# A change to a kernel

A Trainium2 kernel in Tile for eight cores. Each change is traced through the code before it is run; then its result is given, and at the end why.

## The inputs

From the reference program:

~~~python
D_MODEL = 1024
BATCH = 1
SEQ = 512
DEPTH = 2
N_MIXERS = 2
HEAD_DIM = 64
N_MIX_HEADS = 12
N_MEM_HEADS = 4
MEM_LEN = 256
D_MIX = N_MIX_HEADS * HEAD_DIM
D_MEM = N_MEM_HEADS * HEAD_DIM
D_CAT = D_MIX + D_MEM
D_FF = -(-8 * D_MODEL // (3 * 256)) * 256
N_REL_BUCKETS = 32
REL_MAX_EXACT = 16
REL_MAX_DIST = 2048
Q_BLOCK = 128
NSA_KV_HEADS = 2
NSA_GROUP = N_MIX_HEADS // NSA_KV_HEADS
CMP_LEN = 32
CMP_STRIDE = 16
CMP_HIDDEN = 256
SEL_BLOCK = 64
N_SEL = 16
WINDOW = 512
N_BRANCH = 3
FORCE_BONUS = 1e4
NSA_IN = D_MIX + 6 * NSA_KV_HEADS * HEAD_DIM + N_MIX_HEADS * N_BRANCH + D_MEM
Q_LORA = 256
KV_LORA = 128
IDX_HEADS = 8
IDX_DIM = 64
DSA_TOPK = 256
DSA_IN = Q_LORA + KV_LORA + IDX_DIM + IDX_HEADS + D_MEM
N_NSA_LAYERS = (DEPTH + 1) // 2
N_DSA_LAYERS = DEPTH // 2
NEG = -1e30
EPS = 1e-6
kernel_name = 'hybrid_nsa_dsa_memory_trunk'
~~~

The reference program's inputs, by name, type and shape, before any split over the cores:

~~~text
x: bfloat16 [1, 512, 1024]
mem: bfloat16 [1, 256, 1024]
rel_bias: bfloat16 [32, 12]
norm_mix: bfloat16 [2, 1024]
norm_ffn: bfloat16 [2, 1024]
norm_mem: bfloat16 [2, 1024]
w_mem_kv: bfloat16 [2, 1024, 512]
w_out: bfloat16 [2, 1024, 1024]
ffn_gate: bfloat16 [2, 1024, 2816]
ffn_up: bfloat16 [2, 1024, 2816]
ffn_down: bfloat16 [2, 2816, 1024]
nsa_w_in: bfloat16 [1, 1024, 1828]
nsa_gate_b: bfloat16 [1, 36]
nsa_cmp_pos_k: bfloat16 [1, 32, 64]
nsa_cmp_pos_v: bfloat16 [1, 32, 64]
nsa_cmp_k_w1: bfloat16 [1, 2048, 256]
nsa_cmp_k_b1: bfloat16 [1, 256]
nsa_cmp_k_w2: bfloat16 [1, 256, 64]
nsa_cmp_k_b2: bfloat16 [1, 64]
nsa_cmp_v_w1: bfloat16 [1, 2048, 256]
nsa_cmp_v_b1: bfloat16 [1, 256]
nsa_cmp_v_w2: bfloat16 [1, 256, 64]
nsa_cmp_v_b2: bfloat16 [1, 64]
dsa_w_in: bfloat16 [1, 1024, 712]
dsa_q_norm: bfloat16 [1, 256]
dsa_kv_norm: bfloat16 [1, 128]
dsa_w_q_up: bfloat16 [1, 256, 768]
dsa_w_uk: bfloat16 [1, 128, 12, 64]
dsa_w_uv: bfloat16 [1, 128, 12, 64]
dsa_w_q_idx: bfloat16 [1, 256, 512]
dsa_kidx_norm: bfloat16 [1, 64]
norm_final: bfloat16 [1024]
~~~

## The kernel

This version passes the check below. Parts that the changes do not touch are left out, as marked.

~~~python
import math
import ml_dtypes
import numpy as np
import concourse.bass as bass
from concourse import mybir
F32 = mybir.dt.float32
I32 = mybir.dt.int32
F32R = mybir.dt.float32r
BF = mybir.dt.bfloat16
H16 = mybir.dt.float16
AF = mybir.ActivationFunctionType
ALU = mybir.AluOpType
AX = mybir.AxisListType
NEG = -1e30
EPS = 1e-6
ALL = ("core_a", "core_b", "hbm")
GROUPS = [list(range(8))]
PITCH = 1280
def input_shard_spec():
    return {
        "w_mem_kv": (None, None, ALL),
        "ffn_gate": (None, None, ALL),
# ... lines 23 to 31 left out
def rel_bucket(n):
    if n < 16:
        return n
    v = np.float32(np.log(np.float32(n) / np.float32(16))) / np.float32(math.log(2048 / 16)) * np.float32(16)
    return min(16 + int(v), 31)
def constants():
    c = np.zeros((128, 1056), np.float32)
# ... lines 39 to 47 left out
    tie = np.tile(-np.arange(512, dtype=np.float32) * np.float32(1e-30), (32, 1))
    return c.astype(ml_dtypes.bfloat16), tie
def kernel(tc, ins, outs):
# ... lines 51 to 56 left out
    scr = nc.dram_tensor("bias_scratch", [13, PITCH], BF, kind="Internal")
    import contextlib
    es = contextlib.ExitStack()
    with es:
# ... lines 61 to 63 left out
        def S(name, shape, dt=H16, tag=None):
            return sb.tile(shape, dt, name=name, tag=tag or name)
        def W(tag, shape, dt=H16, bufs=2, share=None):
            return wk.tile(shape, dt, name=tag, tag=share or tag, bufs=bufs)
        def WA(nm, shape, dt=H16):
            return wk.tile(shape, dt, name=nm, tag="WA", bufs=4)
        def WB(nm, shape, dt=H16):
            return wk.tile(shape, dt, name=nm, tag="WB", bufs=3)
        def P(tag, bufs):
            return ps.tile([128, 512], F32, name="ps" + tag, tag=tag, bufs=bufs)
        def PS_():
            return P("S", 3)
        def PF():
            return P("F", 2)
        def PT():
            return P("T", 2)
        def PM():
            return P("M", 1)
        es.enter_context(tc.manual_schedule())
        pid = nc.sync.partition_id()
        def after(load, ins):
            tc.add_manual_dep(load.ins, ins.ins.name, mybir.DependencyInfo(mybir.DependencyClass.Sync, mybir.DependencyReason.DATA), reason="pace loads")
# ... lines 86 to 98 left out
        for n, nm in enumerate(("norm_mix", "norm_mem", "norm_ffn", "norm_final")):
            for l in (0, 1):
                nidx[(nm, l if n < 3 else None)] = 16 * n
                if l and n < 3:
                    nidx[(nm, 1)] += 8
        def load_norm(eng, n, nm):
            src = ins[nm].rearrange("l (k p) -> (l k) p", p=128) if n < 3 else ins[nm].rearrange("(k p) -> k p", p=128)
            eng.dma_start(out=rows[16 * n:16 * n + src.shape[0], :], in_=src)
        cst = S("cst", [128, 1056], BF)
        xo = S("xo", [64, 1024], BF)
        win = sb.tile([128, 8, 1828], BF, name="win", tag="win")
        wsrc = ins["nsa_w_in"][0].rearrange("(k p) n -> p k n", p=128)
        early = sb.tile([128, 8192], BF, name="early", tag="yrecv")
# ... lines 112 to 119 left out
        B = S("B", [128, 2, 3, 512], BF)
# ... lines 121 to 142 left out
        def load_bias(h):
            ts = []
            for T in range(3):
                nk = 256 * (h + 1)
                src = bass.AP(scr, 4 * T * PITCH + 511 - 256 * h, [[PITCH, 4], [-1, 32], [1, nk]])
                ts.append(nc.sync.dma_start(out=B[:, h, T, 0:nk], in_=src))
            return ts[0]
        def loads_b():
            nc.sync.dma_start(out=scr[:, bass.ds(pid * 32, 1024)], in_=gtab[:])
            nc.sync.dma_start(out=win[:, :, 0:384], in_=wsrc[:, :, 0:384])
            nc.sync.dma_start(out=win[:, :, 384:768], in_=wsrc[:, :, 384:768])
            load_bias(0)
# ... lines 155 to 167 left out
        def load_wout(l):
            t = sb.tile([128, 8, 1024], BF, name="wout%d" % l, tag="wout")
            src = ins["w_out"][l].rearrange("(k p) n -> p k n", p=128)
            def piece(a):
                return lambda: nc.sync.dma_start(out=t[:, 2 * a:2 * a + 2, :], in_=src[:, 2 * a:2 * a + 2, :])
            return t, [piece(a) for a in range(4)]
        def load_ffn(l):
            g = sb.tile([128, 8, 352], BF, name="wg%d" % l, tag="wg")
            u = sb.tile([128, 8, 352], BF, name="wu%d" % l, tag="wu")
            d = sb.tile([128, 3, 1024], BF, name="wd%d" % l, tag="wd")
            return (g, u, d), [
                lambda: nc.sync.dma_start(out=g[:], in_=ins["ffn_gate"][l].rearrange("(k p) n -> p k n", p=128)),
                lambda: nc.sync.dma_start(out=u[:], in_=ins["ffn_up"][l].rearrange("(k p) n -> p k n", p=128)),
                lambda: nc.sync.dma_start(out=d[:, 0:2, :], in_=ins["ffn_down"][l, 0:256, :].rearrange("(k p) n -> p k n", p=128)),
                lambda: nc.sync.dma_start(out=d[0:96, 2, :], in_=ins["ffn_down"][l, 256:352, :]),
            ]
# ... lines 184 to 199 left out
        def load_vecs2():
            p = PM()
            pe.matmul(p[:, 0:24], lhsT=rows[32:56, :], rhs=ident[32:56, 32:56], start=True, stop=True)
            dve.tensor_copy(vecs[:, 32:56], p[:, 0:24])
            pool.tensor_tensor(scmask[:, 0], tie[32:64, 0:256], cm[32:64, :], op=ALU.add)
            pool.tensor_copy(scmask[:, 1], tie[32:64, 0:256])
            pool.tensor_tensor(scmask[:, 2], tie[32:64, 256:512], cm[32:64, :], op=ALU.add)
        def warm(n, bank=PM, src=None):
            p = bank()
            for _ in range(n):
                pe.matmul(p[:], lhsT=(src or cst)[:, 0:128], rhs=(src or cst)[:, 0:512], start=True, stop=True)
        def exchange(dst, src, **kw):
            with tc.collective(replica_groups=GROUPS, shared_outs=[dst], sems=1) as cc:
                inc = cc.remote_dma_broadcast_einops(dst, src, remote_sem=cc.sems[0], **kw)
                cc.wait_inc(cc.sems[0], inc, acquire=[dst])
        def exchanges(parts):
            with tc.collective(replica_groups=GROUPS, shared_outs=[p[0] for p in parts], sems=len(parts)) as cc:
                incs = []
                for n, (dst, src, kw, produce) in enumerate(parts):
                    produce()
                    incs.append(cc.remote_dma_broadcast_einops(dst, src, remote_sem=cc.sems[n], **kw))
                for n, (dst, src, kw, produce) in enumerate(parts):
                    cc.wait_inc(cc.sems[n], incs[n], acquire=[dst])
        def bc(ap2, n):
            return ap2.unsqueeze(2).to_broadcast([ap2.shape[0], ap2.shape[1], n])
# ... lines 225 to 227 left out
            c = -0.703952253
            a = W("nw_a", [128, 128], F32, bufs=3)[0:parts, 0:n]
            dve.tensor_scalar(y.bitcast(I32), v.bitcast(I32), -0.5, float(0x5F1FFFF9), op0=ALU.mult, op1=ALU.add)
            yield
            dve.tensor_tensor(a, y, y, op=ALU.mult)
            yield
            dve.tensor_tensor(a, a, v, op=ALU.mult)
            yield
            dve.scalar_tensor_tensor(y, in0=a, scalar=-2.38924456, in1=y, op0=ALU.add, op1=ALU.mult)
            yield
            dve.tensor_tensor(a, y, y, op=ALU.mult)
            yield
            dve.scalar_tensor_tensor(a, in0=a, scalar=-0.5 * c ** 3, in1=v, op0=ALU.mult, op1=ALU.mult)
            yield
            dve.scalar_tensor_tensor(y, in0=a, scalar=1.5 * c, in1=y, op0=ALU.add, op1=ALU.mult)
        def rsqrt_newton(y, v):
            for _ in newton_steps(y, v):
                pass
        def run(tasks, fillers=(), oldest=False):
            tasks = [(a, g) for a, g in tasks]
            fillers = [(a, g) for a, g in fillers]
            rnd = 0
            while tasks or fillers:
                live = [t for t in tasks if t[0] <= rnd]
                for t in (live if oldest else live[::-1]) or [None]:
                    if t and next(t[1], tasks) is tasks:
                        tasks.remove(t)
                    for f in [f for f in fillers if f[0] <= rnd]:
                        if next(f[1], fillers) is fillers:
                            fillers.remove(f)
                rnd += 1
        def rstd_of(ss_ap, n, dim, parts=128):
            t = W("rs_t", [128, 64], F32)
            dve.tensor_scalar(t[0:parts, 0:n], ss_ap, 1.0 / dim, EPS, op0=ALU.mult, op1=ALU.add)
            r = W("rs_r", [128, 64], F32)
            rsqrt_newton(r[0:parts, 0:n], t[0:parts, 0:n])
            return r
        def norm_begin(gkey, bank):
            return {"g": nidx[gkey], "sq": WA("sq", [128, 8, 64], F32R), "hg": WB("hg", [128, 8, 64], F32), "p": bank()}
        def norm_part(nm, h_sb, c0, c1):
            act.activation(nm["sq"][:, c0:c1], h_sb[:, c0:c1], AF.Square)
            pool.tensor_tensor(nm["hg"][:, c0:c1], h_sb[:, c0:c1], bc(vecs[:, nm["g"] + c0:nm["g"] + c1], 64), op=ALU.mult)
            for k in range(c0, c1):
                pe.matmul(nm["p"][:, 0:64], lhsT=ones_r[:], rhs=nm["sq"][:, k, :], start=(k == 0), stop=(k == 7))
        def norm_rstd(nm):
            r = rstd_of(nm["p"][:, 0:64], 64, 1024)
            return lambda n: r[:].unsqueeze(1).to_broadcast([128, n, 64])
        def split(src, hi, lo, scale=1.0):
            act.mul(hi, src, scale)
            if len(src.shape) == 4:
                for h in range(src.shape[1]):
                    dve.scalar_tensor_tensor(lo[:, h], in0=src[:, h], scalar=scale, in1=hi[:, h], op0=ALU.mult, op1=ALU.subtract)
            else:
                dve.scalar_tensor_tensor(lo, in0=src, scalar=scale, in1=hi, op0=ALU.mult, op1=ALU.subtract)
        def nat(every, n):
            return every[:, :, n, :].rearrange("p r (h i) -> p h r i", h=2)
        W0 = {}
        rmem0 = S("rmem0", [128, 8, 256], F32)
        rmem1 = S("rmem1", [128, 8, 192], F32)
        rk0 = rmem0[:, :, 0:128].bitcast(H16)
        rv0 = rmem0[:, :, 128:256]
        rk1 = rmem1[:, :, 0:128].bitcast(H16)
        rv1 = rmem1[:, :, 128:192].bitcast(H16)
        def mem_stats():
            ss = W0["ss"] = W("mss", [128, 2], F32)
            junk = early[:, 7168:8192]
            for b in range(2):
                act.activation(junk, memx[:, b, :], AF.Square, accum_out=ss[:, b:b + 1])
        def g_mem_scale():
            ss = W0["ss"]
            t = W("mrs_t", [128, 2], F32)
            dve.tensor_scalar(t[:], ss[:], 1.0 / 1024, EPS, op0=ALU.mult, op1=ALU.add)
            yield
            r = W("mrs_r", [128, 2], F32)
            yield from newton_steps(r[:], t[:])
            yield
            rb = W("mrb", [128, 2, 128], F32, bufs=1)
            for b in range(2):
                dve.tensor_scalar(rb[:, b], ones_f[:], r[:, b:b + 1], None, op0=ALU.mult)
            yield
            pr = PF()
            for b in range(2):
                pe.matmul(pr[:, 128 * b:128 * b + 128], lhsT=rb[:, b], rhs=idf[:], start=True, stop=True)
            yield
            rT = W("mrT", [64, 256], F32, bufs=1)
            act.copy(rT[:], pr[0:64, 0:256])
            W0["r"], W0["rT"] = r, rT
        wg32 = early[:, 5120:7168].bitcast(F32).rearrange("p (l k n) -> p l k n", l=2, k=8)
        def g_mem_T():
            wgh = W0["wgh"] = W("wgh", [128, 2, 8, 64], H16, bufs=1)
            wgl = W0["wgl"] = W("wgl", [128, 8, 64], H16, bufs=1)
            o = nidx[("norm_mem", 0)]
            pool.tensor_tensor(wg32[:, 0], wmem[:, 0], bc(vecs[:, o:o + 8], 64), op=ALU.mult)
            for b in range(2):
                for k4 in range(2):
                    p = PF()
                    for k in range(4):
                        kk = 4 * k4 + k
                        pe.matmul(p[:, 128 * k:128 * k + 128], lhsT=memx[:, b, 128 * kk:128 * kk + 128], rhs=ident, start=True, stop=True)
                    yield
                    (act.copy if k4 else dve.tensor_copy)(memT[:, 4 * k4:4 * k4 + 4, 128 * b:128 * b + 128], p[:].rearrange("p (k m) -> p k m", k=4))
                    if b == 0 and k4 == 0:
                        act.copy(wgh[:, 0], wg32[:, 0])
                        pool.tensor_tensor(wgl[:], wg32[:, 0], wgh[:, 0], op=ALU.subtract)
                    yield
        def mem_w1():
            o = nidx[("norm_mem", 1)]
            pool.tensor_tensor(W0["wgh"][:, 1], wmem[:, 1], bc(vecs[:, o:o + 8], 64), op=ALU.mult)
        def g_memory(l):
            snd = W("msnd%d" % l, [128, 256 - 64 * l], F32, bufs=1)
            sk = snd[:, 0:128].bitcast(H16)
            wgh, wgl, r, rT = W0["wgh"], W0["wgl"], W0["r"], W0["rT"]
            ws = [wgh[:, l], wgl[:]][0:2 - l]
            n = 8 * len(ws)
            bank = PT if l else PF
            p = bank()
            i = 0
            for w in ws:
                for k in range(8):
                    pe.matmul(p[0:64, 0:256], lhsT=w[:, k, :], rhs=memT[:, k, :], start=(i == 0), stop=(i == n - 1))
                    i += 1
                yield
            if l == 0:
                k32 = W("k32", [64, 256], F32, bufs=1)
                dve.tensor_tensor(k32[:], p[0:64, 0:256], rT[0:64, :], op=ALU.mult)
                yield
            p2 = bank()
            for b in range(2):
                i = 0
                for w in ws:
                    for k in range(8):
                        pe.matmul(p2[:, 64 * b:64 * b + 64], lhsT=memT[:, k, 128 * b:128 * b + 128], rhs=w[:, k, :], start=(i == 0), stop=(i == n - 1))
                        i += 1
                yield
            if l == 0:
                act.copy(sk[0:64], k32[:])
                yield
                dve.tensor_tensor(sk[64:128], k32[:], sk[0:64], op=ALU.subtract)
                sv = snd[:, 128:256]
            else:
                pool.memset(sk[64:128], 0.0)
                dve.tensor_tensor(sk[0:64], p[0:64, 0:256], rT[0:64, :], op=ALU.mult)
                sv = snd[:, 128:192].bitcast(H16)
            dve.tensor_tensor(sv.rearrange("p (b d) -> p b d", b=2), p2[:, 0:128].rearrange("p (b d) -> p b d", b=2), bc(r[:, 0:2], 64), op=ALU.mult)
            yield
            exchange((rmem1 if l else rmem0)[:], snd[:], repeat="R p f -> S p R f")
            if l == 0:
                W0["mem"] = True
                mem_w1()
        def transpose32(Psb, n, tag="PT32"):
            pt = PT()
            for kb in range(n):
                pe.transpose(pt[:, 128 * kb:128 * kb + 128], Psb[:, 128 * kb:128 * kb + 128], idf[:])
            t = WB(tag, [128, 4, 128], F32)
            act.copy(t[:, 0:n, :], pt[:, 0:128 * n].rearrange("p (k r) -> p k r", r=128))
            return t
        def mem_attend(l, qm, OT, rk, rv):
# ... lines 385 to 389 left out
            nm = W("mnm", [128, 2], F32)
            dve.tensor_reduce(nm[:], p[:].rearrange("p (t m) -> p t m", t=2), axis=AX.X, op=ALU.max, negate=True)
            yield
            sm = W("msm", [128, 2], F32)
# ... lines 394 to 418 left out
        def proj_out(OT, hT, wout, gkey):
            nm = norm_begin(gkey, PF)
            n = OT.shape[2] // 64
            ps_ = [PM(), PS_()]
            for ch in range(2):
                for c in range(4):
                    cc = 4 * ch + c
                    for k in range(8):
                        pe.matmul(ps_[ch][:, 64 * n * c:64 * n * (c + 1)], lhsT=wout[:, k, 128 * cc:128 * cc + 128], rhs=OT[:, k, :], start=(k == 0), stop=(k == 7))
                cs = slice(4 * ch, 4 * ch + 4)
                pv_ = ps_[ch][:, 0:256 * n].rearrange("p (c a i) -> p c a i", c=4, a=n)
                for a in range(n):
                    dve.tensor_tensor(hT[:, cs], hT[:, cs], pv_[:, :, a, :], op=ALU.add)
            for ch in range(2):
                norm_part(nm, hT, 4 * ch, 4 * ch + 4)
            return nm
        ffn_gates = []
        YP = ((0, 4), (4, 6), (6, 8))
        def ffn(l, hT, wts, nm):
            wg, wu, wd = wts
            np_ = 2 if l == 0 else 1
            hs = [W("hn", [128, 8, 64], H16) for _ in range(np_)]
            ev = sb.tile([128, 8192], H16, name="ev%d" % l, tag="ev")
            if l == 0:
                gm1 = g_memory(1)
                for _ in range(3):
                    next(gm1)
                warm(4)
            else:
                warm(14)
            rb = norm_rstd(nm)
            hg = nm["hg"]
            def hi(kh):
                cs = slice(4 * kh, 4 * kh + 4)
                return lambda: dve.tensor_tensor(hs[0][:, cs], hg[:, cs], rb(4), op=ALU.mult)
            def lo():
                dve.tensor_tensor(hg[:], hg[:], rb(8), op=ALU.mult)
                dve.tensor_tensor(hs[1][:], hg[:], hs[0][:], op=ALU.subtract)
# ... lines 457 to 469 left out
            acts = [sb.tile([128, 3, 512], H16, name="act%d_%d" % (l, i), tag="actT%d" % i) for i in range(np_)]
            ms = [128, 128, 96]
            pgs = [[PS_(), PS_()], [PS_(), PF()], [PT(), PT()]]
            for i, src in enumerate(srcs):
                for t in range(3):
                    m = ms[t]
                    for w, p in ((wg, pgs[t][0]), (wu, pgs[t][1])):
                        for kk, x in enumerate(src):
                            k = 4 * i + kk if i < 2 else kk
                            mm = pe.matmul(p[0:m, :], lhsT=w[:, k, 128 * t:128 * t + m], rhs=x, start=(i == 0 and kk == 0), stop=(i == len(srcs) - 1 and k == 7))
                            if i == len(srcs) - 1 and t == 0 and kk == 0 and w is wg:
                                ffn_gates.append(mm)
            for t in range(3):
# ... lines 483 to 488 left out
                if np_ == 1:
                    dve.scalar_tensor_tensor(acts[0][0:m, t, :], in0=gs[0:m, :], scalar=0.5, in1=pu[0:m, :], op0=ALU.mult, op1=ALU.mult)
                else:
                    dve.scalar_tensor_tensor(gs[0:m, :], in0=gs[0:m, :], scalar=0.5, in1=pu[0:m, :], op0=ALU.mult, op1=ALU.mult)
                    act.copy(acts[0][0:m, t, :], gs[0:m, :])
                    pool.tensor_tensor(acts[1][0:m, t, :], gs[0:m, :], acts[0][0:m, t, :], op=ALU.subtract)
            ys = sb.tile([128, 4096], F32, name="ys%d" % l, tag="ev")
            yr = sb.tile([128, 4608], F32, name="yr%d" % l, tag="yrecv")
            ysend, yrecv = [], []
            so = ro = 0
            for n, (a, b) in enumerate(YP):
                f32 = l == 0 and n > 0
                nh = 2 if l == 0 and n == 0 else 1
                w = 64 * nh * (b - a) if f32 else 32 * nh * (b - a)
                nr = 9 if f32 else 8
                sv, rv_ = ys[:, so:so + 8 * w], yr[:, ro:ro + nr * w]
                so += 8 * w
                ro += nr * w
                if not f32:
                    sv, rv_ = sv.bitcast(H16), rv_.bitcast(H16)
                pat = "p (r a c i) -> p r a c i"
# ... lines 510 to 512 left out
            def down(n):
                a0, b0 = YP[n]
                def go():
                    dps = [f() for f in banks[n]]
                    for tt in ((0, 1), (2,)):
                        for c in range(b0 - a0):
                            cc = a0 + c
                            p = dps[c]
                            for t in tt:
                                m = ms[t]
                                for a in acts:
                                    pe.matmul(p[:], lhsT=wd[0:m, t, 128 * cc:128 * cc + 128], rhs=a[0:m, t, :], start=(t == 0 and a is acts[0]), stop=(t == 2 and a is acts[-1]))
                            if t == 2:
                                src = p[:].rearrange("p (r i) -> p r i", r=8)
                                if ysend[n].shape[2] == 2:
                                    split(src, ysend[n][:, :, 0, c, :], ysend[n][:, :, 1, c, :])
                                else:
                                    (dve.tensor_copy if c % 2 else act.copy)(ysend[n][:, :, 0, c, :], src)
                return go
            if l == 0:
# ... lines 533 to 537 left out
        def y_sum0(yrecv, after_piece):
            for n, (a, b) in enumerate(YP):
                if n == 0:
                    psum = PT()
                    for r in range(8):
                        for hl in range(2):
                            pe.matmul(psum[:, 0:64 * b], lhsT=id16[:], rhs=yrecv[n][:, r, hl].rearrange("p c i -> p (c i)"), start=(r == 0 and hl == 0), stop=(r == 7 and hl == 1))
                    dve.tensor_tensor(hT[:, a:b], hT[:, a:b], psum[:, 0:64 * b].rearrange("p (c i) -> p c i", c=b), op=ALU.add)
                else:
                    dve.tensor_reduce(hT[:, a:b], yrecv[n][:, :, 0].rearrange("p r c i -> p c i r"), axis=AX.X, op=ALU.add)
                after_piece(a, b)
# ... lines 549 to 574 left out
        def rbc(n):
            return rs0[:].unsqueeze(1).to_broadcast([128, n, 64])
        def proj(p_ap, c0, m):
            i = 0
            for xx in (xn, xl):
                for k in range(8):
                    last = pe.matmul(p_ap, lhsT=win[:, k, c0:c0 + m], rhs=xx[:, k, :], start=(i == 0), stop=(i == 15))
                    i += 1
            return last
        snd = W("snd", [128, 384], F32, bufs=1)
        kvs = snd[:, 0:256].bitcast(H16).rearrange("p (n i) -> p n i", n=8)
        pack = sb.tile([128, 4096], F32, name="pack", tag="ev")
# ... lines 587 to 593 left out
        pv = PS_()
        for br in range(2):
            lastv = proj(pv[:, 64 * br:64 * br + 64], 1152 + 256 * br, 128)
        dve.tensor_copy(hT[:], px)
        kr = W("kr", [128, 4, 64], F32, bufs=1)
# ... lines 599 to 634 left out
        gates = S("gates", [128, 2, 3, 3], F32)
        def g_gates():
            pr = PF()
            pe.matmul(pr[0:64, 0:1], lhsT=rs0[0:1, :], rhs=ones_f[0:1, 0:1], start=True, stop=True)
            i = 0
            for xx in (xn, xl):
                for k in range(8):
                    pe.matmul(pr[0:64, 64:100], lhsT=xx[:, k, :], rhs=win[:, k, 1536:1572], start=(i == 0), stop=(i == 15))
                    i += 1
            for t in range(2):
                proj(pr[:, 128 + 64 * t:192 + 64 * t], 1572 + 128 * t, 128)
            yield
            rc = W("rc64", [64, 1], F32)
            dve.tensor_copy(rc[:], pr[0:64, 0:1])
            yield
            dve.scalar_tensor_tensor(gl[:], in0=pr[0:64, 64:100], scalar=rc[:], in1=gb[:], op0=ALU.mult, op1=ALU.add)
            qm = W("qm32", [128, 2, 64], F32, bufs=1)
            dve.scalar_tensor_tensor(qm[:], in0=pr[:, 128:256].rearrange("p (j i) -> p j i", j=2), scalar=0.125, in1=rbc(2), op0=ALU.mult, op1=ALU.mult)
            yield
            act.activation(gl[:], gl[:], AF.Tanh, scale=0.5)
            yield
            dve.tensor_scalar(gl[:], gl[:], 0.5, 0.5, op0=ALU.mult, op1=ALU.add)
            yield
            for h in range(2):
                for hh in range(4):
                    pool.tensor_copy(gates[32 * hh:32 * hh + 32, h], gl[32 * h:32 * h + 32, :].rearrange("p (t a b) -> p t a b", t=3, a=4)[:, :, hh, :])
            for e in range(2):
                st = slice(64 * e, 64 * e + 64)
                ot = slice(64 - 64 * e, 128 - 64 * e)
                act.copy(Qm1[st, e:4:2, :], qm[st])
                yield
                dve.tensor_tensor(Qm2[st, e:4:2, :], qm[st], Qm1[st, e:4:2, :], op=ALU.subtract)
                pool.tensor_copy(Qm1[ot, e:4:2, :], Qm1[st, e:4:2, :])
                pool.tensor_copy(Qm2[ot, e:4:2, :], Qm2[st, e:4:2, :])
                yield
        Vt = [S("V%d" % br, [128, 4, 128], F32) for br in range(2)]
        cr = S("cr", [128, 8, 64], F32)
        kc = S("kc", [128, 2, 31])
        vc = S("vc", [31, 128], F32)
        PcT = sb.tile([31, 6, 128], F32, name="PcT", tag="PcT")
        o32 = S("o32", [128, 6, 64], F32)
        oc32 = S("oc32", [128, 6, 64], F32)
        csum = W("csum", [128, 6], F32)
        def g_values():
            for br in range(2):
                vn = WB("vn", [128, 512], F32)
                dve.tensor_copy(vn[:].rearrange("p (h r i) -> p h r i", h=2, r=8), vr[:, :, br, :].rearrange("p r (h i) -> p h r i", h=2))
                yield
                pt = PT()
                for kb in range(4):
                    pe.transpose(pt[:, 128 * kb:128 * kb + 128], vn[:, 128 * kb:128 * kb + 128], idf[:])
                yield
                act.copy(Vt[br][:], pt[:].rearrange("p (k d) -> p k d", k=4))
                yield
        def g_compress():
            for h in range(2):
                src = kvr[:, :, 4:8, :].rearrange("p r n (g x) -> p r (n g) x", g=2)[:, :, :, 16 * h:16 * h + 16]
                (pool if h else dve).tensor_copy(rawN[:, :, h], src.rearrange("p r n x -> p n r x"))
            yield
            yield
            p = PF()
            pe.matmul(p[:, 0:48], lhsT=rows2[:], rhs=ident[0:48, 0:48], start=True, stop=True)
            yield
            dve.tensor_copy(posT[:], p[:, 0:32])
            dve.tensor_copy(vec2[:], p[:, 32:38])
            pool.tensor_copy(w2f[:], w2[:])
            cs = W("cs", [128, 64], F32)
            pool.memset(cs[:], 0.0)
            yield
            rawF = rawN.rearrange("p n h r x -> p n (h r x)")
            p = PF()
            for kv in range(2):
                o = p[32 * kv:32 * kv + 32, 0:124].rearrange("p (a g n) -> p a g n", a=2, g=2)
                for half in range(2):
                    for m in range(8 * half, 8 * half + 8):
                        pe.matmul(o, lhsT=w1[:, kv, m, :], rhs=rawF.rearrange("p (a v g) x -> p a v g x", a=2, v=2)[:, :, kv, :, m:m + 241:8], start=(m == 0), stop=(m == 15))
                    yield
                for m in range(16):
                    pe.matmul(p[32 * kv:32 * kv + 32, 128:129], lhsT=w1[:, kv, m, :], rhs=posT[:, 16 * kv + m:16 * kv + m + 1], start=(m == 0), stop=(m == 15))
            cb = W("cb", [64, 1], F32)
            dve.tensor_tensor(cb[:], p[0:64, 128:129], vec2[0:64, 5:6], op=ALU.add)
            yield
            u = W("cu", [64, 62], F32)
            dve.tensor_scalar(u[:], p[0:64, 0:62], cb[:], None, op0=ALU.add)
            yield
            dve.tensor_tensor(u[:], u[:], p[0:64, 62:124], op=ALU.add)
            yield
            t1 = W("ct1", [64, 62], F32)
            dve.tensor_tensor(t1[:], u[:], u[:], op=ALU.mult)
            yield
            dve.tensor_scalar(t1[:], t1[:], 0.044715, 1.0, op0=ALU.mult, op1=ALU.add)
            yield
            dve.tensor_tensor(t1[:], t1[:], u[:], op=ALU.mult)
            yield
            t2 = W("ct2", [64, 62], F32)
            act.activation(t2[:], t1[:], AF.Tanh, scale=math.sqrt(2.0 / math.pi))
            yield
            dve.scalar_tensor_tensor(t1[:], in0=t2[:], scalar=1.0, in1=u[:], op0=ALU.add, op1=ALU.mult)
            yield
            hc = W("hc", [64, 62], F32)
            dve.tensor_scalar(hc[:], t1[:], 0.5, None, op0=ALU.mult)
            yield
            p = PF()
            pe.matmul(p[:, 0:62], lhsT=w2f[:], rhs=hc[:], start=True, stop=True)
            yield
            act.copy(cs[:, 0:62], p[:, 0:62])
            exchange(cr[:], cs[:], repeat="R p f -> S p R f")
        PARTS = {0: [(0, 0, 4)], 1: [(0, 0, 2), (1, 2, 4)], 2: [(1, 0, 4)]}
        JS = [(h, T) for h in range(2) for T in range(3)]
        def scores(s_ap, T, h, keys, bias):
            for g, a0, a1 in PARTS[T]:
                rs_ = slice(32 * a0, 32 * a1)
                for i, q in enumerate((Q1, Q2)):
                    pe.matmul(s_ap[rs_], lhsT=q[:, h, 4 * T + a0:4 * T + a1, :], rhs=keys(g), start=(i == 0), stop=False, skip_group_check=True)
            pe.matmul(s_ap, lhsT=ident, rhs=bias, start=False, stop=True, skip_group_check=True)
        def vcols(T):
            return slice(64 * PARTS[T][0][0], 64 * PARTS[T][0][0] + 64 * len(PARTS[T]))
        def g_cmp():
            kcv = W("kcv", [128, 62], F32)
            dve.tensor_reduce(kcv[:], cr[:, :, 0:62].rearrange("p r n -> p n r"), axis=AX.X, op=ALU.add)
            yield
            dve.tensor_scalar(kcv[:], kcv[:], vec2[:, 4:5], None, op0=ALU.add)
            yield
            kcf = kc[:].rearrange("p g n -> p (g n)")
            dve.tensor_copy(kcf[0:64], kcv[0:64, :])
            p = PF()
            for g in range(2):
                pe.transpose(p[0:31, 64 * g:64 * g + 64], kcv[64:128, 31 * g:31 * g + 31], idf[64:128, 64:128])
            yield
            dve.tensor_tensor(kcf[64:128], kcv[0:64, :], kcf[0:64], op=ALU.subtract)
            act.copy(vc[:], p[0:31, 0:128])
            yield
            pc = PF()
            pcv = pc[:, 0:192].rearrange("p (a n) -> p a n", a=6)
            for j, (h, T) in enumerate(JS):
                scores(pcv[:, j, 0:31], T, h, lambda g: kc[:, g, :], B[:, h, T, 31:512:16])
            yield
            cmx = W("cmx", [128, 6], F32)
            dve.tensor_reduce(cmx[:], pcv[:, :, 0:31], axis=AX.X, op=ALU.max)
            yield
            csub = W("csub", [128, 6, 31], F32, bufs=1)
            dve.tensor_tensor(csub[:], pcv[:, :, 0:31], bc(cmx[:], 31), op=ALU.subtract)
            yield
            Pc = W("Pc", [128, 6, 31], F32, bufs=1)
            act.activation(Pc[:], csub[:], AF.Exp)
            yield
            dve.tensor_reduce(csum[:], Pc[:], axis=AX.X, op=ALU.add)
            for a2 in range(2):
                pt = PF()
                for a in range(3):
                    pe.transpose(pt[0:31, 128 * a:128 * a + 128], Pc[:, 3 * a2 + a, :], idf[:])
                yield
                if a2 == 0:
                    dve.reciprocal(csum[:], csum[:])
                else:
                    dve.scalar_tensor_tensor(csum[:], in0=cmx[:], scalar=-1e29, in1=csum[:], op0=ALU.is_gt, op1=ALU.mult)
                act.copy(PcT[:, 3 * a2:3 * a2 + 3, :], pt[0:31, 0:384].rearrange("p (a r) -> p a r", a=3))
                yield
            dve.tensor_tensor(csum[:], csum[:], gates[:, :, :, 0].rearrange("p h t -> p (h t)"), op=ALU.mult)
        OT2 = W("OT", [128, 8, 128], bufs=1)
        OTh = OT2[:, :, 0:64]
        OTl = OT2[:, :, 64:128]
        wout0, pending = load_wout(0)
        ffn0, more = load_ffn(0)
        pending += more
        def g_item(j):
            h, T = JS[j]
            nk = 256 * (h + 1)
            w = 64 * len(PARTS[T])
            P32s, sms, pts = [], [], []
            for br in range(2):
                s = PS_()
                def keys(g):
                    kview = kvr[:, :, 2 * br + g, :].rearrange("p r (h i) -> p h r i", h=2)
                    return kview if h == 1 else kview[:, 0]
                pe.matmul(s[:, 0:nk], lhsT=cst[:, 0:128], rhs=cst[:, 0:nk], start=True, stop=True)
                scores(s[:, 0:nk], T, h, keys, B[:, h, T, 0:nk])
                nm = W("nm", [128, 1], F32, bufs=4)
                dve.tensor_reduce(nm[:], s[:, 0:nk], axis=AX.X, op=ALU.max, negate=True)
                P32 = WA("P32", [128, 512], F32)
                sm = W("sm", [128, 1], F32, bufs=8)
                ex = act.activation(P32[:, 0:nk], s[:, 0:nk], AF.Exp, bias=nm[:], scale=1.0, accum_out=sm[:])
                if pending:
                    after(pending.pop(0)(), ex)
                P32s.append(P32)
                sms.append(sm)
                yield
            scs = []
            for br in range(2):
                pts.append(transpose32(P32s[br], nk // 128))
                sc = W("sc", [128, 1], F32, bufs=8)
                dve.reciprocal(sc[:], sms[br][:])
                scs.append(sc)
                yield
            po = PM()
            for br in range(2):
                dve.tensor_tensor(scs[br][:], scs[br][:], gates[:, h, T, 1 + br:2 + br], op=ALU.mult)
                for kb in range(nk // 128):
                    pe.matmul(po[:, 128 * br:128 * br + w], lhsT=pts[br][:, kb, :], rhs=Vt[br][:, kb, vcols(T)], start=(kb == 0), stop=(kb == nk // 128 - 1))
            if not W0["oc"]:
                W0["late"].append(j)
            for n, (g, a0, a1) in enumerate(PARTS[T]):
                rs_ = slice(32 * a0, 32 * a1)
                if W0["oc"]:
                    dve.scalar_tensor_tensor(o32[rs_, j, :], in0=po[rs_, 64 * n:64 * n + 64], scalar=scs[0][rs_], in1=oc32[rs_, j, :], op0=ALU.mult, op1=ALU.add)
                else:
                    dve.tensor_scalar(o32[rs_, j, :], po[rs_, 64 * n:64 * n + 64], scs[0][rs_], None, op0=ALU.mult)
                dve.scalar_tensor_tensor(o32[rs_, j, :], in0=po[rs_, 128 + 64 * n:192 + 64 * n], scalar=scs[1][rs_], in1=o32[rs_, j, :], op0=ALU.mult, op1=ALU.add)
        def g_cmpout():
            po = PF()
            cols = {}
            c = 0
            for j, (h, T) in enumerate(JS):
                w = 64 * len(PARTS[T])
                cols[j] = c
                pe.matmul(po[:, c:c + w], lhsT=PcT[:, j, :], rhs=vc[:, vcols(T)], start=True, stop=True)
                c += w
            yield
            for j in range(6):
                for n, (g, a0, a1) in enumerate(PARTS[JS[j][1]]):
                    rs_ = slice(32 * a0, 32 * a1)
                    c = cols[j] + 64 * n
                    if j % 2:
                        act.activation(oc32[rs_, j, :], po[rs_, c:c + 64], AF.Copy, scale=csum[rs_, j:j + 1])
                    else:
                        dve.tensor_scalar(oc32[rs_, j, :], po[rs_, c:c + 64], csum[rs_, j:j + 1], None, op0=ALU.mult)
                if j % 2:
                    yield
        def g_emit(js):
            n = len(js)
            j0 = js[0]
            late = [j for j in js if j in W0["late"]]
            if late:
                ls = slice(late[0], late[-1] + 1)
                dve.tensor_tensor(o32[:, ls], o32[:, ls], oc32[:, ls], op=ALU.add)
            oh = W("oh", [128, 4, 64], H16, bufs=1)
            olo = W("olo", [128, 4, 64], H16, bufs=1)
            act.copy(oh[:, 0:n], o32[:, j0:j0 + n, :])
            yield
            dve.tensor_tensor(olo[:, 0:n], o32[:, j0:j0 + n, :], oh[:, 0:n], op=ALU.subtract)
            yield
            p = PF()
            for i, o in enumerate((oh, olo)):
                for a in range(n):
                    for e in range(2):
                        pe.matmul(p[64 * e:64 * e + 64, 64 * (n * i + a):64 * (n * i + a) + 64], lhsT=o[:, a, :], rhs=id16[:].rearrange("p (a e i) -> p a e i", a=2, e=2)[:, :, e, :], start=True, stop=True)
            yield
            for j in js:
                h, T = JS[j]
                hs = slice(32 * h, 32 * h + 32)
                c = 64 * (j - j0)
                act.copy(OTh[:, 2 * T:2 * T + 2, hs], p[:, c:c + 64].rearrange("p (a i) -> p a i", a=2))
                dve.tensor_copy(OTl[:, 2 * T:2 * T + 2, hs], p[:, 64 * n + c:64 * n + c + 64].rearrange("p (a i) -> p a i", a=2))
                yield
        def g_mem0():
            while not W0.get("mem"):
                yield
            p = PS_()
            for hm in range(4):
                st = 64 * (hm % 2)
                t = hm // 2
                for i, q in enumerate((Qm1, Qm2)):
                    pe.matmul(p[st:st + 64, 256 * t:256 * t + 256], lhsT=q[:, hm, :], rhs=rk0[:, hm, :], start=(i == 0), stop=(i == 1))
            nm = W("mnm", [128, 2], F32)
            dve.tensor_reduce(nm[:], p[:].rearrange("p (t m) -> p t m", t=2), axis=AX.X, op=ALU.max, negate=True)
            sm = W("msm", [128, 2], F32)
            Pm = WA("P32", [128, 512], F32)
            for t in range(2):
                act.activation(Pm[:, 256 * t:256 * t + 256], p[:, 256 * t:256 * t + 256], AF.Exp, bias=nm[:, t:t + 1], scale=1.0, accum_out=sm[:, t:t + 1])
            yield
            rc = W("mrc", [128, 2], F32)
            dve.reciprocal(rc[:], sm[:])
            PTm = transpose32(Pm, 4)
            yield
            po = PM()
            for t in range(2):
                for b in range(2):
                    pe.matmul(po[:, 128 * t:128 * t + 128], lhsT=PTm[:, 2 * t + b, :], rhs=rv0[:, 4 + 2 * t:6 + 2 * t, 64 * b:64 * b + 64], start=(b == 0), stop=(b == 1))
            o = W("o32m", [128, 2, 64], F32, bufs=1)
            for t in range(2):
                for e in range(2):
                    st = slice(64 * e, 64 * e + 64)
                    dve.tensor_scalar(o[st, t, :], po[st, 128 * t + 64 * e:128 * t + 64 * e + 64], rc[st, t:t + 1], None, op0=ALU.mult)
            yield
            oh = W("omh", [128, 2, 64], H16, bufs=1)
            olo = W("oml", [128, 2, 64], H16, bufs=1)
            dve.tensor_copy(oh[:], o[:])
            dve.tensor_tensor(olo[:], o[:], oh[:], op=ALU.subtract)
            yield
            p = PF()
            for i, oo in enumerate((oh, olo)):
                for t in range(2):
                    for e in range(2):
                        pe.matmul(p[64 * e:64 * e + 64, 128 * i + 64 * t:128 * i + 64 * t + 64], lhsT=oo[:, t, :], rhs=id16[:, 64 * e:64 * e + 64], start=True, stop=True)
            yield
            act.copy(OTh[:, 6:8, :], p[:, 0:128].rearrange("p (t i) -> p t i", t=2))
            dve.tensor_copy(OTl[:, 6:8, :], p[:, 128:256].rearrange("p (t i) -> p t i", t=2))
        def g_tail():
            yield from g_compress()
            for _ in range(7):
                yield
            yield from g_cmp()
            yield from g_cmpout()
            W0["oc"] = True
            emitted = 0
            while emitted < 6:
                if W0["done"] > emitted:
                    js = list(range(emitted, min(W0["done"], emitted + 4)))
                    emitted = js[-1] + 1
                    yield from g_emit(js)
                else:
                    yield
        W0["oc"] = False
        W0["late"] = []
        W0["done"] = 0
        def g_item_(j):
            yield from g_item(j)
            W0["done"] += 1
        def g_memall():
            mem_stats()
            yield
            yield from g_mem_T()
            yield from g_mem_scale()
            yield from g_memory(0)
        for _ in g_q():
            pass
        gt = g_tail()
        gg = g_gates()
        gm = g_memall()
        warm(9, PF)
        run([(j, g_item_(j)) for j in range(6)] + [(6, g_mem0())],
            [(2, gg), (4, gm), (3, gt), (0, g_values()), (2, gg), (4, gm), (3, gt), (2, gg)], oldest=True)
        load_vecs2()
        nmf = proj_out(OT2, hT, wout0, ("norm_ffn", 0))
        n1 = {}
        def l1_norm_part(a, b):
            if not n1:
                n1.update(norm_begin(("norm_mix", 1), PM))
            norm_part(n1, hT, a, b)
            warm(3, PF)
        yr0 = ffn(0, hT, ffn0, nmf)
        warm(4, PF)
        y_sum0(yr0, l1_norm_part)
        l1w = sb.tile([128, 9792], BF, name="l1w", tag="win")
        dwin = l1w[:, 0:5696].rearrange("p (k n) -> p k n", k=8)
        wqu = l1w[:, 5696:7232].rearrange("p (k n) -> p k n", k=2)
        wqi = l1w[:, 7232:8256].rearrange("p (k n) -> p k n", k=2)
        wuk = l1w[:, 8256:9024]
        wuv = l1w[:, 9024:9792]
        d = nc.sync.dma_start(out=dwin, in_=ins["dsa_w_in"][0].rearrange("(k p) n -> p k n", p=128))
        after(d, ffn_gates[0])
        nc.sync.dma_start(out=wqu, in_=ins["dsa_w_q_up"][0].rearrange("(k p) n -> p k n", p=128))
        nc.sync.dma_start(out=wqi, in_=ins["dsa_w_q_idx"][0].rearrange("(k p) n -> p k n", p=128))
        nc.sync.dma_start(out=wuk, in_=ins["dsa_w_uk"][0].rearrange("r h d -> r (h d)"))
        nc.sync.dma_start(out=wuv, in_=ins["dsa_w_uv"][0].rearrange("r h d -> r (h d)"))
        wout1, pieces = load_wout(1)
        for f in pieces:
            f()
        wukT = sb.tile([64, 12, 128], H16, name="wukT", tag="PcT")
        xn1 = W("hn", [128, 8, 64], H16)
        xl1 = W("hn", [128, 8, 64], H16)
        v1 = W("rs_t", [128, 64], F32)
        dve.tensor_scalar(v1[:], n1["p"][:, 0:64], 1.0 / 1024, EPS, op0=ALU.mult, op1=ALU.add)
# ... lines 998 to 1020 left out
        def proj1(p_ap, c0, c1, precise=False):
            xs = (xn1, xl1) if precise else (xn1,)
            i = 0
            for xx in xs:
                for k in range(8):
                    pe.matmul(p_ap, lhsT=dwin[:, k, c0:c1], rhs=xx[:, k, :], start=(i == 0), stop=(i == 8 * len(xs) - 1))
                    i += 1
# ... lines 1028 to 1047 left out
        ga = newton_steps(cnr[:, 0:2, :].rearrange("p a n -> p (a n)"), cnt[:, 0:2, :].rearrange("p a n -> p (a n)"))
        next(ga)
        dve.scalar_tensor_tensor(cnt[:, 2, :], in0=pn2[:, 0:64], scalar=1.0 / 256, in1=ve[:], op0=ALU.mult, op1=ALU.add)
        gb_ = newton_steps(cnr[:, 2, :], cnt[:, 2, :])
        for _ in ga:
            next(gb_, None)
        cks = W("cks", [128, 2, 64], H16)
        ki32 = W("ki32", [64, 64], F32)
# ... lines 1056 to 1059 left out
        for _ in gb_:
# ... lines 1061 to 1117 left out
        warm(5)
        next(ma)
        sco = S("sco", [96, 256], F32, tag="o32")
        kview = ckr[:, :, 1, :].rearrange("p r (h i) -> p h r i", h=2)
        rls = []
        for s in range(3):
            h = 0 if s == 0 else 1
            khalf = 1 if s == 2 else 0
            rl = WA("rl", [128, 2, 256], F32)
            pl = PS_()
# ... lines 1128 to 1132 left out
        for s, (h, rl) in enumerate(rls):
# ... lines 1134 to 1136 left out
            dve.tensor_tensor(sco[32 * s:32 * s + 32, :], pr_[0:32, 0:256], scmask[:, s], op=ALU.add)
        next(ma)
        for _ in ma:
            pass
# ... lines 1141 to 1165 left out
        def pre_scores(j):
            h, T = JS[j]
            s = PS_()
            nk = 256 * (h + 1)
            pe.matmul(s[:, 0:nk], lhsT=qa[:, h, 4 * T:4 * T + 4, :], rhs=cn[:, 0:nk], start=True, stop=False, skip_group_check=True)
            pe.matmul(s[:, 0:nk], lhsT=ident, rhs=B[:, h, T, 0:nk], start=False, stop=False, skip_group_check=True)
            pre[j] = s
# ... lines 1173 to 1178 left out
        for r in range(16):
            dve.max(lst[:, 8 * r:8 * r + 8], cur[:])
            if r < 15:
                dve.match_replace(work[:], in_to_replace=lst[:, 8 * r:8 * r + 8], in_values=cur[:], imm_value=-3e38)
# ... lines 1183 to 1185 left out
        mg = W("mg", [64, 128], F32)
        dve.tensor_tensor(mg[32:64, 0:127], lst[32:64, 0:127], l2[32:64, 126::-1], op=ALU.min)
        dve.tensor_tensor(mg[32:64, 127:128], lst[32:64, 127:128], l2[32:64, 127:128], op=ALU.max)
        thr = S("thr", [96, 1], F32)
        dve.tensor_copy(thr[0:32, :], lst[0:32, 127:128])
        dve.tensor_reduce(thr[32:64, :], mg[32:64, :], axis=AX.X, op=ALU.max)
        dve.tensor_copy(thr[64:96, :], thr[32:64, :])
        selm = S("selm", [96, 256], BF)
        dve.tensor_scalar(selm[:], sco[:], thr[:], NEG, op0=ALU.is_lt, op1=ALU.mult)
        warm(30)
        def g_item1(j):
            h, T = JS[j]
            nk = 256 * (h + 1)
            if j not in pre:
                pre_scores(j)
            s = pre[j]
# ... lines 1202 to 1204 left out
            nm = W("nm", [128, 1], F32, bufs=4)
            dve.tensor_reduce(nm[:], s[:, 0:nk], axis=AX.X, op=ALU.max, negate=True)
            Pt = WA("Pt", [128, 512], H16)
            sm = W("sm", [128, 1], F32, bufs=8)
# ... lines 1209 to 1218 left out
            PTt = WB("PTt", [128, 4, 128], H16)
            (act.copy if T % 2 else dve.tensor_copy)(PTt[:, 0:nk // 128, :], pt[:, 0:nk].rearrange("p (k r) -> p k r", r=128))
            yield
            po = PF()
# ... lines 1223 to 1225 left out
            act.copy(ol[:, 4 * T:4 * T + 4, 32 * h:32 * h + 32], po[:, 0:128].rearrange("p (a i) -> p a i", a=4))
        run([(2 * (n // 3), g_item1(j)) for n, j in enumerate(order)], oldest=True)
        p = PF()
        for hd in range(12):
# ... lines 1230 to 1234 left out
        fin_t = sb.tile([128, 1536], F32, name="fin_t", tag="B")
# ... lines 1236 to 1260 left out
        r = rstd_of(ss[:, 3:4], 1, 1024, parts=64)
        os_ = [WB("os%d" % q, [64, 512], BF) if q else WA("os%d" % q, [64, 512], BF) for q in range(2)]
        orv = sb.tile([64, 2, 8, 512], BF, name="orv", tag="wout")
        def out_half(q):
            if q == 0:
                return lambda: dve.tensor_scalar(os_[0][:], hgt[0][:], r[0:64, 0:1], None, op0=ALU.mult)
            return lambda: act.activation(os_[1][:], hgt[1][:], AF.Copy, scale=r[0:64, 0:1])
        exchanges([(orv[:, q], os_[q][:], dict(repeat="R p f -> S p R f"), out_half(q)) for q in range(2)])
        for q in range(2):
            for h in range(2):
                (nc.scalar if h else nc.sync).dma_start(out=out[0, 256 * h:256 * h + 256, 512 * q:512 * q + 512].rearrange("(r i) d -> i r d", r=8), in_=orv[32 * h:32 * h + 32, q])
~~~

## The check

Each version is built for the chip and then run in the instruction-level simulator with its race detector on. The run must end, and the outputs must be finite and agree with the reference within bounds. A version can fail by a data race, a semaphore race, a deadlock, NaN or inf, wrong values, a read of memory that it has not written, or a refusal by the build. The simulator fills memory that was never written with NaN and refuses most reads of bytes that still belong to an earlier tile. Tile gives a tile its slot at its first write; tiles of one tag take their slots in the order in which the code first writes them, while other ready work may be reordered; a deadlock over slots is found when the kernel is built.

## Change 1, to the kernel above

~~~diff
--- before.py
+++ after.py
@@ -256,6 +256,20 @@
                         if next(f[1], fillers) is fillers:
                             fillers.remove(f)
                 rnd += 1
+        def schedule(gens, now):
+            gens = [list(g) for g in gens]
+            while gens:
+                t = min(max(g[0], now) for g in gens)
+                g = next(g for g in gens if max(g[0], now) == t)
+                now = t
+                W0["now"] = now
+                v = next(g[1], gens)
+                if v is gens:
+                    gens.remove(g)
+                    continue
+                cost, delay = v or g[2]
+                now += cost
+                g[0] = now + delay
         def rstd_of(ss_ap, n, dim, parts=128):
             t = W("rs_t", [128, 64], F32)
             dve.tensor_scalar(t[0:parts, 0:n], ss_ap, 1.0 / dim, EPS, op0=ALU.mult, op1=ALU.add)
@@ -346,7 +360,7 @@
                 for k in range(8):
                     pe.matmul(p[0:64, 0:256], lhsT=w[:, k, :], rhs=memT[:, k, :], start=(i == 0), stop=(i == n - 1))
                     i += 1
-                yield
+                yield 1.0, 0.1
             if l == 0:
                 k32 = W("k32", [64, 256], F32, bufs=1)
                 dve.tensor_tensor(k32[:], p[0:64, 0:256], rT[0:64, :], op=ALU.mult)
@@ -690,8 +704,7 @@
             for h in range(2):
                 src = kvr[:, :, 4:8, :].rearrange("p r n (g x) -> p r (n g) x", g=2)[:, :, :, 16 * h:16 * h + 16]
                 (pool if h else dve).tensor_copy(rawN[:, :, h], src.rearrange("p r n x -> p n r x"))
-            yield
-            yield
+            yield 0, 1.3
             p = PF()
             pe.matmul(p[:, 0:48], lhsT=rows2[:], rhs=ident[0:48, 0:48], start=True, stop=True)
             yield
@@ -708,7 +721,7 @@
                 for half in range(2):
                     for m in range(8 * half, 8 * half + 8):
                         pe.matmul(o, lhsT=w1[:, kv, m, :], rhs=rawF.rearrange("p (a v g) x -> p a v g x", a=2, v=2)[:, :, kv, :, m:m + 241:8], start=(m == 0), stop=(m == 15))
-                    yield
+                    yield 0.5, 0.0
                 for m in range(16):
                     pe.matmul(p[32 * kv:32 * kv + 32, 128:129], lhsT=w1[:, kv, m, :], rhs=posT[:, 16 * kv + m:16 * kv + m + 1], start=(m == 0), stop=(m == 15))
             cb = W("cb", [64, 1], F32)
@@ -803,6 +816,9 @@
             w = 64 * len(PARTS[T])
             P32s, sms, pts = [], [], []
             for br in range(2):
+                while W0["wa"] >= 3 + br:
+                    yield 0, 0.15
+                W0["wa"] += 1
                 s = PS_()
                 def keys(g):
                     kview = kvr[:, :, 2 * br + g, :].rearrange("p r (h i) -> p h r i", h=2)
@@ -818,14 +834,19 @@
                     after(pending.pop(0)(), ex)
                 P32s.append(P32)
                 sms.append(sm)
-                yield
+                yield 0.5 + 0.5 * h, (0.7 + 0.2 * h if br else 0.0)
             scs = []
             for br in range(2):
+                while W0["wb"] >= 2 + br:
+                    yield 0, 0.15
+                W0["wb"] += 1
+                W0["wa"] -= 1
                 pts.append(transpose32(P32s[br], nk // 128))
                 sc = W("sc", [128, 1], F32, bufs=8)
                 dve.reciprocal(sc[:], sms[br][:])
                 scs.append(sc)
-                yield
+                yield 0.15 + 0.2 * h, (0.75 if br else 0.3 + 0.3 * h)
+            W0["wb"] -= 2
             po = PM()
             for br in range(2):
                 dve.tensor_tensor(scs[br][:], scs[br][:], gates[:, h, T, 1 + br:2 + br], op=ALU.mult)
@@ -888,7 +909,11 @@
                 yield
         def g_mem0():
             while not W0.get("mem"):
-                yield
+                yield 0, 0.3
+            yield 0, 6.0
+            while W0["wa"] >= 4:
+                yield 0, 0.15
+            W0["wa"] += 1
             p = PS_()
             for hm in range(4):
                 st = 64 * (hm % 2)
@@ -901,11 +926,16 @@
             Pm = WA("P32", [128, 512], F32)
             for t in range(2):
                 act.activation(Pm[:, 256 * t:256 * t + 256], p[:, 256 * t:256 * t + 256], AF.Exp, bias=nm[:, t:t + 1], scale=1.0, accum_out=sm[:, t:t + 1])
-            yield
+            yield 1.0, 1.7
+            while W0["wb"] >= 3:
+                yield 0, 0.15
+            W0["wb"] += 1
+            W0["wa"] -= 1
             rc = W("mrc", [128, 2], F32)
             dve.reciprocal(rc[:], sm[:])
             PTm = transpose32(Pm, 4)
-            yield
+            yield 0.35, 0.75
+            W0["wb"] -= 1
             po = PM()
             for t in range(2):
                 for b in range(2):
@@ -931,8 +961,7 @@
             dve.tensor_copy(OTl[:, 6:8, :], p[:, 128:256].rearrange("p (t i) -> p t i", t=2))
         def g_tail():
             yield from g_compress()
-            for _ in range(7):
-                yield
+            yield 0, 3.5
             yield from g_cmp()
             yield from g_cmpout()
             W0["oc"] = True
@@ -952,7 +981,7 @@
             W0["done"] += 1
         def g_memall():
             mem_stats()
-            yield
+            yield 0, 0
             yield from g_mem_T()
             yield from g_mem_scale()
             yield from g_memory(0)
@@ -962,8 +991,16 @@
         gg = g_gates()
         gm = g_memall()
         warm(9, PF)
-        run([(j, g_item_(j)) for j in range(6)] + [(6, g_mem0())],
-            [(2, gg), (4, gm), (3, gt), (0, g_values()), (2, gg), (4, gm), (3, gt), (2, gg)], oldest=True)
+        W0["wa"] = W0["wb"] = 0
+        def g_gates_():
+            yield from g_gates()
+            W0["gg"] = True
+        def g_tail_():
+            while not W0.get("gg"):
+                yield 0, 0.3
+            yield from g_tail()
+        schedule([(31.5, g_gates_(), (0.1, 0.3)), (28.0, g_values(), (0.2, 0.4)), (35.0, g_tail_(), (0.1, 0.35)), (37.0, g_memall(), (0.25, 0.35))]
+                 + [(27.0 + 0.01 * j, g_item_(j), (0.5, 0.5)) for j in range(6)] + [(30.0, g_mem0(), (0.3, 0.6))], 27.0)
         load_vecs2()
         nmf = proj_out(OT2, hT, wout0, ("norm_ffn", 0))
         n1 = {}
~~~

### Trace

1. The hunks, in order.
 - `schedule`: a new host-side loop over `[ready time, generator, default (cost, delay)]`. It touches no memory itself but sets the order in which code is written out.
 - `g_memory`: `yield 1.0, 0.1` after each weight pass. Its `p` is a PF bank.
 - `g_compress`: two bare yields become `yield 0, 1.3`; the inner yield becomes `0.5, 0.0`. Its `p` is a PF bank.
 - `g_item`: counters `W0["wa"]` and `W0["wb"]` around tags WA (4 slots) and WB (3 slots), with new yield values.
 - `g_mem0`: the same counters, plus a 6.0 delay after `mem` is set.
 - `g_tail`: seven yields become `0, 3.5`. `g_memall`: first yield `0, 0`.
 - The call: `run(...)` becomes `schedule(...)` starting at 27.0, with gates at 31.5, values at 28.0, tail at 35.0 (after `gg`), memory at 37.0, items at 27.00 to 27.05 and `g_mem0` at 30.0.

2. The selection rule. `t = min(max(g[0], now) ...)`, then the first list entry with that `t`. Among generators already ready, list order decides: gates, values, tail, memory, items 0 to 5, mem0. After a step, `now += cost` and `g[0] = now + delay`. A yield of `(0, 0.3)` is a non-empty tuple and hence true, so `v or g[2]` keeps it; a bare yield gives None and takes the default. No error closes the loop early.

3. Do the zero-cost polls spin for ever? Each has a positive delay (0.15 or 0.3), so a polling generator's ready time moves past `now` and others are chosen. `g_memall`'s `0, 0` occurs once. This closes.

4. Names. `g_gates_` and `g_tail_` create fresh generators. The older `gt`, `gg` and `gm` are made but never advanced, so their bodies never execute. `W0["wa"] = W0["wb"] = 0` runs before `schedule`. No new operand reaches an engine.

5. Slots of WA. An item takes one per branch under `wa >= 3 + br` and gives it back where `transpose32` reads it. At most four are counted, and `g_mem0` counts its own. WA closes for this phase as far as the printed code uses it.

6. Slots of WB. `g_values` also writes `vn = WB("vn", ...)`, which `wb` does not count. Could a fourth tile be needed while three are held? That depends on the order, so the first trips are run by hand with wa = wb = 0.
 - 27.0: item 0, branch 0; wa 1; `yield 0.5, 0.0`. now 27.5, item 0 ready at 27.5.
 - 27.5: item 0 is first of the ready items; branch 1; wa 2; `yield 0.5, 0.7`. now 28.0, item 0 ready at 28.7.
 - 28.0: values is ready and ahead of the items: writes `vn` for br 0. now 28.2, values ready at 28.6.
 - 28.2: item 1, branch 0; wa 3. now 28.7.
 - 28.7: values transposes `vn`. now 28.9, values ready at 29.3.
 - 28.9: item 0, first transpose; wb 1, wa 2; `yield 0.15, 0.3`. now 29.05, item 0 ready at 29.35.
 - 29.05: item 1, branch 1; wa 3. now 29.55, item 1 ready at 30.25.
 - 29.55: values copies into `Vt[0]`. now 29.75, values ready at 30.15.
 - 29.75: item 0, second transpose; wb 2, wa 2; `yield 0.15, 0.75`. now 29.9, item 0 ready at 30.65.
 - 29.9: item 2, branch 0; wa 3. now 30.4 (mem0 only polls from 30.0 on, at cost 0).
 - 30.4: values writes `vn` for br 1. now 30.6, values ready at 31.0. WB holds two PT32 tiles and this `vn`: three of three.
 - 30.6: item 1 finds wb = 2 and polls; item 2, branch 1; wa 4. now 31.1.
 - 31.1: values transposes the second `vn`. now 31.3, values ready at 31.7.

 In this stretch no fourth WB tile is asked for, so the WB question closes here.

7. The next trip, at 31.3. Gates is not ready before 31.5, values not before 31.7, tail not before 35.0, memory not before 37.0. Item 0 has been ready since 30.65 and is first among the items, so it resumes after its second transpose yield: `W0["wb"] -= 2`, `po = PM()`, then `dve.tensor_tensor(scs[br][:], scs[br][:], gates[:, h, T, 1 + br:2 + br], op=ALU.mult)`. Who has written `gates` by then?

8. The writer is in `g_gates`: `pool.tensor_copy(gates[32 * hh:32 * hh + 32, h], ...)`. It stands after five yields of that generator (after the `pr` products, the `rc` copy, the `gl`/`qm` step, the tanh and the half-scale). The generator has not started at 31.3. With (0.1, 0.3) per step, the copy comes no earlier than 31.5 + 5 × 0.4 = 33.5. `gates` is allocated with `S("gates", ...)` just before `g_gates`, and no other printed line writes it. Item 0's multiply is therefore written before any write of its operand.

9. Does something hold item 0 back? `g_item` tests only `wa` and `wb`; the flag `W0["gg"]` is tested in `g_tail_` alone. Dependencies come from the history of accesses in traced order, so a read with no earlier write gets no wait on a later one; the later Pool copy would instead be ordered behind the read. The left-out parts of `g_q` run before `schedule` and cannot delay item 0 in this loop. Nothing closes it.

10. The old order for comparison. `run` advanced every due filler once per live task. In round 2 three items were live and `gg` was listed three times, nine calls, enough to pass the gates copy; item 0 reached its multiply in round 4. That lead existed only through the filler listing, which the change removes.

11. A second read in the same step. `pe.matmul(po[...], lhsT=pts[br][:, kb, :], rhs=Vt[br][:, kb, vcols(T)], ...)` runs for br 0 and 1. `Vt[0]` was written at 29.55. `Vt[1]` is written by `act.copy(Vt[br][:], ...)` in the values step ready at 31.7, after item 0's step at 31.3. So `Vt[1]` is also read before its first write, behind the `gates` read.

12. Remaining places. PF has two banks: tail and memory each hold at most one at a time, since `k32` consumes `g_memory`'s `p` before `p2` is written; `g_mem0` takes PF only after `mem`, when memory has ended; gates finishes before tail begins. Gates, if still open at 37.0, would exclude tail. PF closes. PS banks are consumed inside the step that fills them. For `o32`, an item before `oc` is set goes into `W0["late"]` and takes the plain product, as before.

13. Weighing. The time order is fixed by constants in host code, so the fault does not vary with engine timing: item 0 at 31.3 multiplies by `gates`, whose generator starts at 31.5. It reads a tile that has no write yet, and the `Vt[1]` read follows. If execution went on, unwritten bytes would be NaN, but the unwritten read itself comes first. The forecast is a failure by a read of never-written memory.

Verdict before the run: it reads memory that it has not written, or goes out of bounds (chance of passing: 4 in 100).

### Result

The version read memory that it had not written, or went out of bounds.

~~~text
concourse.bass_interp.WorkerFailure: Worker process crashed during simulation: 1 (exit code 1), 2 (exit code 1), 3 (exit code 1), 4 (exit code 1), 5 (exit code 1), 6 (exit code 1), 7 (exit code 1), 8 (exit code 1)
Worker 1 raised RuntimeError: Attempt to read data for sbuf tensor gates_365 (id: 48) accessed memory that's uninitialized
(The other workers' errors are in this exception's `raised`, and on stderr.)
~~~

## Trying a fix

Steps 7 to 9 found it: the message's `gates_365` is the `gates` tile that item 0 multiplies by at 31.3. The repair must hold that step until `gg`; step 11's `Vt[1]` is the same slip, so `g_values` gets a flag too.

~~~diff
--- before.py
+++ after.py
@@ -701,4 +701,5 @@
                 act.copy(Vt[br][:], pt[:].rearrange("p (k d) -> p k d", k=4))
                 yield
+            W0["vt"] = True
         def g_compress():
             for h in range(2):
@@ -817,7 +818,8 @@
             P32s, sms, pts = [], [], []
             for br in range(2):
-                while W0["wa"] >= 3 + br:
+                while W0["wa"] >= 3 + br or W0["st"] < j:
                     yield 0, 0.15
                 W0["wa"] += 1
+                W0["st"] += br
                 s = PS_()
                 def keys(g):
@@ -838,7 +840,8 @@
             scs = []
             for br in range(2):
-                while W0["wb"] >= 2 + br:
+                while W0["wb"] >= 2 + br or W0["tr"] < j:
                     yield 0, 0.15
                 W0["wb"] += 1
+                W0["tr"] += br
                 W0["wa"] -= 1
                 pts.append(transpose32(P32s[br], nk // 128))
@@ -847,4 +850,6 @@
                 scs.append(sc)
                 yield 0.15 + 0.2 * h, (0.75 if br else 0.3 + 0.3 * h)
+            while not (W0.get("gg") and W0.get("vt")) or W0["done"] < j:
+                yield 0, 0.15
             W0["wb"] -= 2
             po = PM()
@@ -992,5 +997,5 @@
         gm = g_memall()
         warm(9, PF)
-        W0["wa"] = W0["wb"] = 0
+        W0["wa"] = W0["wb"] = W0["st"] = W0["tr"] = 0
         def g_gates_():
             yield from g_gates()
~~~

Both reads now follow their writes. Item 0 keeps two WB tiles until about 35.1, leaving one for `vn`. Several items then poll together, and `g_emit` counts on items finishing in index order, so `st`, `tr` and `done` keep that order. The lowest unfinished item competes with at most one `g_mem0` tile in each tag, so no wait closes a circle. The remaining risk is an order or bank fault in the left-out lines, judged moderate. Chance of passing: 80 in 100.

The patched version passed the check.

The run confirms that both reads now follow their writes; the patched version was not run on a chip. It cures the fault but orders more than that needs: items wait for the whole of `g_gates`, and `st`, `tr` and `done` forbid overtaking, which serves the count that `g_emit` relies on and not the reported read. It gives up that overlap, and no run tested those counters alone. `g_mem0` reads `Qm1` and `Qm2` behind `mem` and chosen times; a test of `gg` belongs there too.

## Why change 1 failed

The rule is this: Tile orders accesses by the history it has traced, and `schedule` fixes when the kernel is built the order in which they are traced. A read traced before any write of its tile has nothing to wait for.

Before the change `run` protected these lines only by its counts: the sixth of round 2's nine `gg` calls reaches the copy, two rounds before item 0 multiplied.

A chip would be harmed: by the code's order the multiply takes whatever bytes the slot holds, and the later copy is ordered behind it (not run).

The trace in hindsight. Steps 7 to 9 decided it; the times up to 31.3, the five yields and 33.5 recount correctly, as do the nine calls in step 10. Two side remarks are false. Step 1, "Its `p` is a PF bank": `bank = PT if l else PF`, so it holds for layer 0, the one that `schedule` runs, while layer 1 uses PT. Step 6, "mem0 only polls from 30.0 on": mem0 is last in the list and items 3 to 5 stay ready, so it is not picked before 31.3. Neither touches the cause. The result settles the `gates` read; step 11's `Vt[1]` read is not in the message shown, and the patched version closes it through `vt`.

To carry over. When a change replaces the host loop that interleaves generators, run the new order by hand up to each generator's first read of every tile that another generator writes, and check that the write is traced first. A flag secures that order; chosen start times secure it only as long as the costs and delays stay as they are.
